# A change to a kernel

A Trainium2 kernel in raw Bass. Each change is traced through the code before it is run; then its result is given, and at the end why.

## The inputs

From the reference program:

~~~python
D_MODEL = 1024
BATCH = 1
SEQ = 512
DEPTH = 1
HEAD_DIM = 64
DSA_HEADS = 8
DSA_Q_RANK = 256
DSA_KV_RANK = 128
IDX_HEADS = 4
IDX_DIM = 64
DSA_TOPK_MAX = 256
MOBA_HEADS = 8
MOBA_BLOCK = 256
MOBA_TOPK = 3
D_FF = 2816
N_MOD = 9
DSA_Q_CHUNK = 128
MOBA_Q_CHUNK = 16
EPS = 1e-6
DSA_WIDTH = DSA_HEADS * HEAD_DIM
MOBA_WIDTH = MOBA_HEADS * HEAD_DIM
IN_SPLITS = (DSA_Q_RANK, DSA_KV_RANK, IDX_DIM, IDX_HEADS, MOBA_WIDTH, MOBA_WIDTH, MOBA_WIDTH, D_MODEL, D_MODEL)
IN_WIDTH = DSA_Q_RANK + DSA_KV_RANK + IDX_DIM + IDX_HEADS + 3 * MOBA_WIDTH + 2 * D_MODEL
kernel_name = "hybrid_dsa_moba_macaron_adaln"
_drawn_inputs = setup_inputs
def setup_inputs(seed: int = 0) -> dict:
    key = jax.random.key(seed)
    ks = jax.random.split(key, 32)
    def nrm(k, shape, scale):
        return jax.random.normal(k, shape, jnp.float32) * scale
    def gain(k, shape):
        return 1.0 + 0.02 * jax.random.normal(k, shape, jnp.float32)
    L = DEPTH
    return {
        "x": nrm(ks[0], (BATCH, SEQ, D_MODEL), 1.0),
        "c": nrm(ks[1], (BATCH, D_MODEL), 1.0),
        "w_ada": nrm(ks[2], (L, D_MODEL, N_MOD * D_MODEL), 0.1 * D_MODEL ** -0.5),
        "b_ada": nrm(ks[3], (L, N_MOD * D_MODEL), 0.01),
        "g_ffn1": gain(ks[4], (L, D_MODEL)),
        "w1_ffn1": nrm(ks[5], (L, D_MODEL, D_FF), D_MODEL ** -0.5),
        "w3_ffn1": nrm(ks[6], (L, D_MODEL, D_FF), D_MODEL ** -0.5),
        "w2_ffn1": nrm(ks[7], (L, D_FF, D_MODEL), D_FF ** -0.5),
        "g_mix": gain(ks[8], (L, D_MODEL)),
        "w_in": nrm(ks[9], (L, D_MODEL, IN_WIDTH), D_MODEL ** -0.5),
        "g_cq": gain(ks[10], (L, DSA_Q_RANK)),
        "g_ckv": gain(ks[11], (L, DSA_KV_RANK)),
        "g_kidx": gain(ks[12], (L, IDX_DIM)),
        "b_kidx": nrm(ks[13], (L, IDX_DIM), 0.01),
        "w_uq": nrm(ks[14], (L, DSA_Q_RANK, DSA_HEADS, HEAD_DIM), DSA_Q_RANK ** -0.5),
        "w_qidx": nrm(ks[15], (L, DSA_Q_RANK, IDX_HEADS, IDX_DIM), DSA_Q_RANK ** -0.5),
        "w_uk": nrm(ks[16], (L, DSA_KV_RANK, DSA_HEADS, HEAD_DIM), DSA_KV_RANK ** -0.5),
        "w_uv": nrm(ks[17], (L, DSA_KV_RANK, DSA_HEADS, HEAD_DIM), DSA_KV_RANK ** -0.5),
        "w_proj_dsa": nrm(ks[18], (L, DSA_WIDTH, D_MODEL), DSA_WIDTH ** -0.5),
        "w_proj_moba": nrm(ks[19], (L, MOBA_WIDTH, D_MODEL), MOBA_WIDTH ** -0.5),
        "w_out": nrm(ks[20], (L, D_MODEL, D_MODEL), D_MODEL ** -0.5),
        "g_ffn2": gain(ks[21], (L, D_MODEL)),
        "w1_ffn2": nrm(ks[22], (L, D_MODEL, D_FF), D_MODEL ** -0.5),
        "w3_ffn2": nrm(ks[23], (L, D_MODEL, D_FF), D_MODEL ** -0.5),
        "w2_ffn2": nrm(ks[24], (L, D_FF, D_MODEL), D_FF ** -0.5),
        "g_final": gain(ks[25], (D_MODEL,)),
    }
def setup_inputs(seed=0):
    import zlib
    import numpy as np
    out = dict(_drawn_inputs(seed))
    spreads = {}
    factors = {'g_ffn1': 2.668, 'g_ckv': 8.0, 'b_kidx': 2.989, 'g_ffn2': 7.078, 'g_final': 2.799}
    for name, (base, spread) in spreads.items():
        noise = np.random.default_rng([zlib.crc32(name.encode()), seed]).standard_normal(out[name].shape)
        drawn = base * np.exp(spread * noise) if base else spread * noise
        out[name] = __import__('jax').numpy.asarray(drawn.astype(out[name].dtype))
    for name, factor in factors.items():
        out[name] = (out[name] * factor).astype(out[name].dtype)
    return out
~~~

## The kernel

This version passes the check below. Parts that the changes do not touch are left out, as marked.

~~~python
from contextlib import ExitStack
import concourse.bass as bass
from concourse import mybir
F32 = mybir.dt.float32
F32R = mybir.dt.float32r
ALU = mybir.AluOpType
ACT = mybir.ActivationFunctionType
AX = mybir.AxisListType
P = 128
SEQ = 512
D_MODEL = 1024
D_FF = 2816
HEADS = 8
HEAD_DIM = 64
IDX_HEADS = 4
TOPK = 128
EPS = 1e-6
KD = D_MODEL // P
KF = D_FF // P
KH = KF // 2
QT = SEQ // P
HP = HEADS // 2
N_MOD = 9
RAW = 4
SPL = 2
U_UP = [0, 108]
U_DOWN = [44, 152]
U_LAT = 60
U_QKV = 64
U_GATE = 76
U_MERGE = 92
U_OUT = 100
# ... lines 33 to 40 stand in the diff
def build_layer(nc, x_in, c_in, w_ada, b_ada, g_ffn1, w1_ffn1, w3_ffn1, w2_ffn1, g_mix, w_in, g_cq, g_ckv,
                g_kidx, b_kidx, w_uq, w_qidx, w_uk, w_uv, w_proj_dsa, w_proj_moba, w_out, g_ffn2, w1_ffn2,
                w3_ffn2, w2_ffn2, g_final, out):
    ctx = ExitStack()
    with ctx:
        base = -(-nc.sbuf_base // 64) * 64
        def at(name, shape, offset, dt=F32):
            return nc.alloc_sbuf_tensor_at(name, [P] + shape, dt, offset=base + offset)
# ... lines 49 to 51 left out
        xT = at("xT", [KD, SEQ], 45056)
        h_hi = at("h_hi", [KD, SEQ], 61440, F32R)
        h_lo = at("h_lo", [KD, SEQ], 77824, F32R)
        big = 94208
        g_hi = at("g_hi", [KF, SEQ], big, F32R)
        g_lo = at("g_lo", [KF, SEQ], big + 45056, F32R)
# ... lines 58 to 64 stand in the diff
        dv = at("dv", [QT, SEQ], big + 16384)
        qi = at("qi", [2, SEQ], big + 24576)
        ki = at("ki", [SEQ], big + 28672)
# ... lines 68 to 86 left out
        s_uv = at("s_uv", [SEQ], big + 92160)
        lat_r = at("lat_r", [2, SEQ], big + 108544)
        kn = at("kn", [QT, P], big + 112640)
# ... lines 90 to 97 stand in the diff
        cols = at("cols", [P], msc + 1024)
        rows = at("rows", [P], big + 81920)
        ada_acc = at("ada_acc", [2, P], msc + 1536)
        mods = at("mods", [N_MOD * KD], msc + 2560)
        c_act = at("c_act", [KD], msc + 2880)
        a_mul = at("a_mul", [3, KD], msc + 2944)
        o_mul = at("o_mul", [3, KD], msc + 3072)
        stats = at("stats", [QT, 6], msc + 3200)
        mean = at("mean", [QT, 2], msc + 3328)
        k_rstd = at("k_rstd", [QT, 2], msc + 3392)
        widx = at("widx", [QT, IDX_HEADS], msc + 3456)
# ... lines 109 to 114 stand in the diff
            return ctx.enter_context(nc.semaphore(name))
        s_in = sem("s_in")
        s_rows = sem("s_rows")
        raw_in = [sem(f"raw_in{r}") for r in range(RAW)]
        hi_done = sem("hi_done")
        lo_done = sem("lo_done")
        unit_done = sem("unit_done")
        silu_done = sem("silu_done")
        g_done = sem("g_done")
# ... lines 124 to 150 stand in the diff
        xt_psum = sem("xt_psum")
        mod_done = sem("mod_done")
# ... lines 153 to 183 left out
        mg_y = sem("mg_y")
        yhi_done = sem("yhi_done")
# ... lines 186 to 191 stand in the diff
        def ktiles(w):
            return w.rearrange("(k p) n -> p k n", p=P)
# ... lines 194 to 197 left out
        w_ada_v = ktiles(w_ada[0])
# ... lines 199 to 203 left out
        def split(u):
            return u + 1 + RAW
# ... lines 206 to 220 left out
        def split_lo(dve, u4, j, nk):
            dve.wait_ge(hi_done, 4 * u4 + j + 1)
            nc.vector.tensor_tensor(w_lo[j % SPL][:, 0:nk * P], raw[j][:, 0:nk * P],
                                    w_hi[j % SPL][:, 0:nk * P].bitcast(F32), ALU.subtract).then_inc(lo_done, 1)
# ... lines 225 to 227 left out
        def lo_u(dve, u):
            if u < N_UNITS:
                split_lo(dve, u // 4, u % 4, nk_of(u))
        def mm3(bank, j, kk, rhs_hi, rhs_lo, start, stop):
            hi = w_hi[j % SPL][:, kk * P:(kk + 1) * P]
            lo = w_lo[j % SPL][:, kk * P:(kk + 1) * P]
            nc.tensor.matmul(ps[:, bank, :], hi, rhs_hi, start=start, stop=False)
            nc.tensor.matmul(ps[:, bank, :], hi, rhs_lo, start=False, stop=False)
            return nc.tensor.matmul(ps[:, bank, :], lo, rhs_hi, start=False, stop=stop)
        def unit(bank, j, rhs_hi, rhs_lo, nk=KD, k0=0, start=True, stop=True):
            for kk in range(nk):
# ... lines 239 to 293 stand in the diff
                    load_cols(sp, U_UP[f] + 4 * i + j, j, w_up[f][j % 2], i * (2 * P) + (j // 2) * P, 0, KD)
            with sp.Fori(0, KD // 2) as i:
                for j in range(4):
                    load_cols(sp, U_DOWN[f] + 4 * i + j, j, w_dn[f], i * (2 * P) + (j // 2) * P, (j % 2) * KH, KH)
        def pe_ada(pe, n, slot):
# ... lines 299 to 329 stand in the diff
            split_hi(act, U_UP[f] // 4 + i + (jp == 1), (2 * jp + 2) % 4, nk)
            act.wait_ge(unit_done, u + 1 + SPL)
            act.wait_ge(g_done, pair + 1)
            nc.scalar.activation(tmp[:, jp, :], ps[:, 2 * jp, :], ACT.Silu).then_inc(silu_done, 1)
            split_hi(act, U_UP[f] // 4 + i + (jp == 1), (2 * jp + 3) % 4, nk)
            act.wait_ge(g_done, pair + 1 + 2)
            nc.scalar.activation(g_hi[:, bass.ds(2 * i + jp, 1), :], tmp[:, 2 + jp:3 + jp, :],
                                 ACT.Copy).then_inc(ghi_done, 1)
            if f == 0:
# ... lines 339 to 345 stand in the diff
            for q in (2, 3):
                split_lo(dve, U_UP[f] // 4 + i + (jp == 1), (2 * jp + q) % 4, nk)
            dve.wait_ge(silu_done, pair + 1)
            dve.wait_ge(unit_done, U_UP[f] + 4 * i + 2 * jp + 2 + SPL)
            nc.vector.tensor_tensor(tmp[:, 2 + jp, :], tmp[:, jp, :], ps[:, 2 * jp + 1, :],
                                    ALU.mult).then_inc(g_done, 1)
            dve.wait_ge(ghi_done, pair + 1)
            nc.vector.tensor_tensor(g_lo[:, bass.ds(2 * i + jp, 1), :], tmp[:, 2 + jp:3 + jp, :],
                                    g_hi[:, bass.ds(2 * i + jp, 1), :].bitcast(F32), ALU.subtract).then_inc(glo_done, 1)
        def pairs(eng, f, step):
            with eng.Fori(0, KF // 2 - 1) as i:
                step(eng, f, i, 0, KD)
                step(eng, f, i, 1, KD)
            step(eng, f, KF // 2 - 1, 0, KD)
            step(eng, f, KF // 2 - 1, 1, KH)
# ... lines 361 to 369 stand in the diff
        def dve_down(dve, f):
            if f == 0:
# ... lines 372 to 396 stand in the diff
        block = ctx.enter_context(nc.Block())
        @block.sync
        def _(sp):
            for r, src in ((R_BADA, b_ada), (R_G1, g_ffn1), (R_GM, g_mix), (R_G2, g_ffn2), (R_CQ, g_cq), (R_CKV, g_ckv),
                           (R_C, c_in)):
                v = src[0].rearrange("(r n) -> r n", n=P)
                sp.dma_start(rows[r:r + v.shape[0], :], v).then_inc(s_rows, 16)
            sp.dma_start(rows[R_GF:R_GF + KD, :], g_final.rearrange("(r n) -> r n", n=P)).then_inc(s_rows, 16)
            for r, src in ((R_GK, g_kidx), (R_BK, b_kidx)):
                for half in range(2):
# ... lines 407 to 415 stand in the diff
            for q in range(4):
                load_cols(sp, U_QKV + q, q, w_in_v, QKV_COL + q * P, 0, KD)
            sp.wait_ge(unit_done, done(U_LAT - 1))
            sp.dma_start(s_uq[:], w_uq[0].rearrange("(k p) h d -> p k (h d)", p=P)).then_inc(small_in, 16)
            sp.dma_start(s_qidx[:], w_qidx[0].rearrange("(k p) h d -> p k (h d)", p=P)).then_inc(small_in, 16)
            sp.dma_start(s_uk[:], w_uk[0].rearrange("p h d -> p (h d)")).then_inc(small_in, 16)
            sp.dma_start(s_uv[:], w_uv[0].rearrange("p h d -> p (h d)")).then_inc(small_in, 16)
            with sp.Fori(0, 6) as i:
                for j in range(4):
                    load_cols(sp, U_QKV + 4 + 4 * i + j, j, w_in_v, i * (4 * P) + (QKV_COL + (4 + j) * P), 0, KD)
            for q in range(KD):
                load_unit(sp, U_MERGE + q, q % 4, w_pd_v[:, :, q * P:(q + 1) * P], w_pm_v[:, :, q * P:(q + 1) * P], KD)
# ... lines 428 to 439 stand in the diff
            pe.sem_inc(ada_used, 2)
            pe.wait_ge(s_rows, 16 * 12)
            pe.wait_ge(const_done, 2)
            nc.tensor.transpose(ps[:, B_MOD, 0:N_ROWS], rows[0:N_ROWS, :], ident[0:N_ROWS, 0:N_ROWS]).then_inc(cols_psum, 1)
            pe.wait_ge(s_in, 16 * QT)
            for k in range(KD):
                bank = (0, 1, 2, 3)[k % 4]
                if k >= 4:
                    pe.wait_ge(x_done, k - 3)
# ... lines 449 to 478 stand in the diff
            nc.tensor.matmul(ps[:, 4, :], ones[:, :], lat_sq[:, 0, :], start=True, stop=False)
            nc.tensor.matmul(ps[:, 4, :], ones[:, :], lat_sq[:, 1, :], start=False, stop=True).then_inc(lat_psum, 1)
            nc.tensor.matmul(ps[:, 6, :], ones[:, :], lat_sq[:, 2, :], start=True, stop=True).then_inc(lat_psum, 1)
            pe.wait_ge(evac, 4)
            for t in range(QT):
                last = nc.tensor.transpose(ps[:, 7, t * 68:(t + 1) * 68], kiw[0:68, t * P:(t + 1) * P], ident[0:68, 0:68])
            last.then_inc(lat_psum, 1)
# ... lines 486 to 488 left out
            for t in range(QT):
                last = nc.tensor.transpose(ps[:, 7, t * P:(t + 1) * P], kn[:, t, :], ident[:, :])
            last.then_inc(kn_psum, 1)
            pe.wait_ge(small_in, 64)
            for n in range(14):
# ... lines 494 to 496 left out
                if n < 6:
                    for r in range(2):
                        w = s_qidx[:, r, n * P:(n + 1) * P] if n < 2 else s_uq[:, r, (n - 2) * P:(n - 1) * P]
                        last = nc.tensor.matmul(ps[:, bank, :], w, cq[:, r, :], start=r == 0, stop=r == 1)
                elif n < 10:
                    last = nc.tensor.matmul(ps[:, bank, :], s_uk[:, (n - 6) * P:(n - 5) * P], ckv[:, :], start=True, stop=True)
                else:
                    last = nc.tensor.matmul(ps[:, bank, :], ckv[:, (n - 10) * P:(n - 9) * P], s_uv[:, :], start=True, stop=True)
# ... lines 505 to 508 left out
            for t in range(QT):
# ... lines 510 to 514 left out
                for hp in range(HP):
                    last = nc.tensor.transpose(ps[:, bank, hp * P:(hp + 1) * P], mvT[:, hp, t * P:(t + 1) * P], ident[:, :])
# ... lines 517 to 541 left out
            def transposes(n):
# ... lines 543 to 546 left out
                for s in range(c + 1):
                    last = nc.tensor.transpose(ps[:, B_T[n % 2], s * P:(s + 1) * P], prob[:, n % 3, s * P:(s + 1) * P], ident[:, :])
                last.then_inc(pt_psum, 1)
            def values(n):
# ... lines 551 to 556 left out
                for s in range(c + 1):
                    last = nc.tensor.matmul(ps[64 * e:64 * e + 64, B_O[pair % 2], c * P:(c + 1) * P],
# ... lines 559 to 568 left out
            for q in range(KD):
# ... lines 570 to 572 left out
                for half in range(2):
                    for kk in range(HP):
                        tile = (1 - half) * HP + kk
                        pe.wait_ge(olo_done, 2 * HP if half == 0 else HP)
                        last = mm3(2 * (q % 2) + half, q, half * HP + kk, h_hi[:, tile, :], h_lo[:, tile, :], kk == 0, kk == HP - 1)
                last.then_inc(unit_done, 1)
            for q in range(KD):
                u = U_OUT + q
                pe.wait_ge(lo_done, split(u))
                if q < 4:
                    pe.wait_ge(mg_free, 2 * KD if q >= 2 else 2 * KD - 2)
                else:
                    pe.wait_ge(x_done, 2 * KD + q - 3)
                for kk in range(KD):
                    if q == 0:
                        pe.wait_ge(ylo_done, kk + 1)
                    last = mm3(q % 4, u, kk, y_hi[:, kk, :], y_lo[:, kk, :], kk == 0, kk == KD - 1)
# ... lines 590 to 612 stand in the diff
            def copy_out(u, dst, func=ACT.Copy, scale=1.0):
                act.wait_ge(unit_done, done(u))
                nc.scalar.activation(dst, ps[:, u % 4, :], func, scale=scale).then_inc(evac, 1)
            lat = [cq[:, 0, :], cq[:, 1, :], ckv[:, :], kiw[:, :]]
            for q in range(16):
                u = U_LAT + q
# ... lines 619 to 632 left out
            for c in range(1, QT):
                for h in range(IDX_HEADS):
# ... lines 635 to 639 left out
                    nc.scalar.activation(relu[:, n % 3, 0:(c + 1) * P], ps[:, 4 + n % 3, 0:(c + 1) * P], ACT.Relu,
                                         scale=(IDX_HEADS * 64) ** -0.5).then_inc(is_relu, 1)
# ... lines 642 to 651 left out
            def exps(n):
                c = steps[n][3]
                act.wait_ge(m_done, n + 1)
                nc.scalar.activation(prob[:, n % 3, 0:(c + 1) * P], prob[:, n % 3, 0:(c + 1) * P], ACT.Exp,
                                     bias=nmax[:, n % 4, :], accum_out=psumq[:, n % 4, :]).then_inc(e_done, 1)
# ... lines 657 to 663 left out
            def o_high(pair):
                act.wait_ge(pv_done, 8 * (pair + 1))
                nc.scalar.activation(h_hi[:, pair, :], ps[:, B_O[pair % 2], :], ACT.Copy).then_inc(ohi_done, 1)
# ... lines 667 to 673 left out
            for q in range(KD):
                hi_u(act, U_MERGE + q + 2)
# ... lines 676 to 722 stand in the diff
            dve_h(dve, 1)
            for q in range(4):
                lo_u(dve, U_LAT + q + 2)
            lo_u(dve, U_QKV + 2)
            lo_u(dve, U_QKV + 3)
            dve.wait_ge(lat_psum, 1)
            nc.vector.tensor_scalar(lat_r[:, 0, :], ps[:, 4, :], 1.0 / 256, EPS, ALU.mult, ALU.add).then_inc(lat_dve, 1)
            dve.wait_ge(lat_psum, 2)
            nc.vector.tensor_scalar(lat_r[:, 1, :], ps[:, 6, :], 1.0 / 128, EPS, ALU.mult, ALU.add).then_inc(lat_dve, 1)
            dve.wait_ge(lat_psum, 3)
            nc.vector.tensor_copy(kw[:, :, :], ps[:, 7, 0:QT * 68].rearrange("p (t n) -> p t n", t=QT)).then_inc(lat_dve, 1)
# ... lines 734 to 745 left out
            for t in range(QT):
                for half in range(2):
                    last = nc.vector.tensor_scalar(kn[:, t, 64 * half:64 * half + 64], kw[:, t, 0:64], mean[:, t, 0:1],
# ... lines 749 to 844 left out
            for q in range(KD):
                lo_u(dve, U_MERGE + q + 2)
                dve.wait_ge(unit_done, done(U_MERGE + q))
                m = mrg[:, q % 2]
                nc.vector.tensor_tensor(m[:, 0, :], ps[:, 2 * (q % 2), :], gate[:, q, :], ALU.mult).then_inc(mg_free, 1)
                nc.vector.tensor_tensor(m[:, 1, :], ps[:, 2 * (q % 2) + 1, :], gate[:, KD + q, :], ALU.mult).then_inc(mg_free, 1)
                dve.wait_ge(mg_free, 2 * q + 2)
                nc.vector.tensor_tensor(m[:, 2, :], m[:, 0, :], m[:, 1, :], ALU.add).then_inc(mg_y, 1)
# ... lines 853 to 882 stand in the diff
                for r, m in enumerate((4, 2)):
                    pool.wait_ge(step, at_ + r + 1)
                    nc.gpsimd.tensor_tensor(a[:, 0:m, :], a[:, 0:m, :], a[:, m:2 * m, :], ALU.add).then_inc(step, 1)
                pool.wait_ge(step, at_ + 3)
                if wait_last is not None:
# ... lines 888 to 907 stand in the diff
            nc.gpsimd.affine_select(out=dist[:, :], in_=dist[:, :], compare_op=ALU.is_ge, fill=MASKED, base=SEQ - P,
                                    pattern=[[-1, SEQ]], channel_multiplier=1).then_inc(dist_done, 1)
            for r, src in enumerate((cq[:, 0, :], cq[:, 1, :], ckv[:, :])):
                pool.wait_ge(evac, r + 1)
                nc.gpsimd.tensor_tensor(lat_sq[:, r, :], src, src, ALU.mult).then_inc(lsq_done, 1)
            pool.wait_ge(is_acc, 3 * IDX_HEADS)
            for c in range(1, QT):
# ... lines 915 to 923 stand in the diff
def kernel(**inputs):
    import numpy as _np
# ... lines 926 to 938 left out
~~~

## The check

Each version is built for the chip and then run in the instruction-level simulator with its race detector on. The run must end, and the outputs must be finite and agree with the reference within bounds. A version can fail by a data race, a semaphore race, a deadlock, NaN or inf, wrong values, a read of memory that it has not written, or a refusal by the build. The simulator fills memory that was never written with NaN and refuses most reads of bytes that still belong to an earlier tile. The race detector takes semaphore waits and drains, with what follows from them, as order. Queue order serves between TensorE's matmuls and transposes, except in the row-tile case below; on another engine it does not order a compute instruction's write after an earlier compute instruction's read, whatever the distance. It also counts as data races, when nothing orders them, two engines on one PSUM bank and 32-partition quadrant, reads included; two matmuls from different row tiles of one tiling mode into one bank and quadrant; and two Pool instructions in which different Q7 cores both read or both write the same 16 partitions, the cores being counted from each operand's start partition. A wait on an engine's compute instruction covers its earlier compute instructions. Most reads of SBUF or PSUM bytes last written under another tensor's name are refused, padding included.

## Change 1, to the kernel above

~~~diff
--- before.py
+++ after.py
@@ -33,8 +33,9 @@
 QKV_COL = 452
 R_BADA, R_G1, R_GM, R_G2, R_GF, R_CQ, R_CKV, R_C, R_GK, R_BK = 0, 72, 80, 88, 96, 104, 106, 107, 115, 116
 N_ROWS = 117
-ADA_FIRST = 20
-ADA_DVE = 8
+ADA_FIRST = 2 * KD
+ADA_GROUPS = 4
+N_ADA = N_MOD * KD - ADA_FIRST
 MASKED = -1.0e30
 FUTURE = -3.0e38
 TAKEN = -3.3e38
@@ -58,7 +59,7 @@
         tmp = at("tmp", [4, SEQ], big + 90112)
         nrm = at("nrm", [4, SEQ], big + 81920)
         ada = at("ada", [4, KD, P], big + 98304)
-        ada0 = at("ada0", [ADA_FIRST, KD, P], big)
+        ada0 = at("ada0", [ADA_GROUPS, KD, 4 * P], big)
         x_tok = at("x_tok", [QT, D_MODEL], big + 98304)
         dq = at("dq", [HP, SEQ], big)
         dk = at("dk", [HP, SEQ], big + 8192)
@@ -90,8 +91,8 @@
         y_hi = at("y_hi", [KD, SEQ], big + 38912, F32R)
         y_lo = at("y_lo", [KD, SEQ], big + 55296, F32R)
         mrg = at("mrg", [2, 3, SEQ], big)
-        out_tok = at("out_tok", [QT, D_MODEL], big)
-        fin = at("fin", [2, SEQ], big + 16384)
+        out_tok = at("out_tok", [QT, D_MODEL], big + 98304)
+        fin = at("fin", [2, SEQ], 61440)
         msc = big + 114688
         ident = at("ident", [P], msc)
         ones = at("ones", [P], msc + 512)
@@ -109,6 +110,9 @@
         nmax = at("nmax", [4, 1], msc + 3520)
         psumq = at("psumq", [4, 1], msc + 3552)
         rsum = at("rsum", [4, 1], msc + 3584)
+        eps = at("eps", [1], msc + 3616)
+        warm = at("warm", [1], msc + 3648)
+        rtok = at("rtok", [QT], msc + 3680)
         ps = ctx.enter_context(nc.psum_tensor("ps", [P, 8, SEQ], F32))
         B_SUM, B_MOD = 4, 5
         def sem(name):
@@ -124,27 +128,24 @@
         ghi_done = sem("ghi_done")
         glo_done = sem("glo_done")
         x_done = sem("x_done")
-        sq_sem = sem("sq_sem")
+        sq_done = sem("sq_done")
+        acc_done = sem("acc_done")
         sum_done = sem("sum_done")
-        ms_done = sem("ms_done")
         sqrt_done = sem("sqrt_done")
         rstd_done = sem("rstd_done")
-        t_done = sem("t_done")
-        h32_done = sem("h32_done")
+        u_done = sem("u_done")
         hhi_done = sem("hhi_done")
         hlo_done = sem("hlo_done")
-        ada0_in = [sem(f"ada0_in{r}") for r in range(4)]
+        ada0_in = [sem(f"ada0_in{r}") for r in range(ADA_GROUPS)]
         ada_in = [sem(f"ada_in{r}") for r in range(4)]
         ada_step = sem("ada_step")
         ada_sum = sem("ada_sum")
         ada_used = sem("ada_used")
-        ada0_dve = sem("ada0_dve")
-        ada0_pool = sem("ada0_pool")
         ada0_sum = sem("ada0_sum")
         dve_ada = sem("dve_ada")
         const_done = sem("const_done")
         const_step = sem("const_step")
-        ada0_step = sem("ada0_step")
+        mod0_done = sem("mod0_done")
         cols_psum = sem("cols_psum")
         cols_done = sem("cols_done")
         cact_done = sem("cact_done")
@@ -186,6 +187,7 @@
         ylo_done = sem("ylo_done")
         fin_done = sem("fin_done")
         fin_psum = sem("fin_psum")
+        fin_tok = sem("fin_tok")
         fin_act = sem("fin_act")
         fin_dve = sem("fin_dve")
         s_out = sem("s_out")
@@ -239,55 +241,56 @@
                 last = mm3(bank, j, kk, rhs_hi[:, k0 + kk, :], rhs_lo[:, k0 + kk, :],
                            start and kk == 0, stop and kk == nk - 1)
             return last
-        def pool_square(pool, n, k):
-            pool.wait_ge(x_done, KD * n + k + 1)
-            if k == 0:
-                if n:
-                    pool.wait_ge(sum_done, n)
-                nc.gpsimd.tensor_tensor(tmp[:, 2, :], xT[:, 0, :], xT[:, 0, :], ALU.mult).then_inc(sq_sem, 1)
+        def act_square(act, n, k):
+            act.wait_ge(x_done, KD * n + k + 1)
+            if k >= 2:
+                act.wait_ge(acc_done, 6 * n + k - 1)
+            nc.scalar.activation(tmp[:, k % 2, :], xT[:, k, :], ACT.Square).then_inc(sq_done, 1)
+        def dve_square_sum(dve, n, k):
+            if not 1 <= k < KD - 1:
                 return
-            c = (2 * KD - 1) * n + 2 * k - 1
-            nc.gpsimd.tensor_tensor(tmp[:, 0, :], xT[:, k, :], xT[:, k, :], ALU.mult).then_inc(sq_sem, 1)
-            pool.wait_ge(sq_sem, c + 1)
-            nc.gpsimd.tensor_tensor(tmp[:, 2, :], tmp[:, 2, :], tmp[:, 0, :], ALU.add).then_inc(sq_sem, 1)
-            if k < KD - 1:
-                pool.wait_ge(sq_sem, c + 2)
+            dve.wait_ge(sq_done, KD * n + k + 1)
+            if k > 1:
+                dve.wait_ge(acc_done, 6 * n + k - 1)
+            nc.vector.tensor_tensor(tmp[:, 2, :], tmp[:, 2 if k > 1 else 0, :], tmp[:, k % 2, :], ALU.add)\
+                .then_inc(acc_done, 1)
         def pe_sum(pe, n):
-            pe.wait_ge(sq_sem, (2 * KD - 1) * (n + 1))
-            nc.tensor.matmul(ps[:, B_SUM, :], ones[:, :], tmp[:, 2, :], start=True, stop=True).then_inc(sum_done, 1)
+            pe.wait_ge(acc_done, 6 * (n + 1))
+            nc.tensor.matmul(ps[:, B_SUM, :], ones[:, :], tmp[:, 2, :], start=True, stop=False)
+            pe.wait_ge(sq_done, KD * (n + 1))
+            nc.tensor.matmul(ps[:, B_SUM, :], ones[:, :], tmp[:, (KD - 1) % 2, :], start=False, stop=True)\
+                .then_inc(sum_done, 1)
+        def act_warm(act, func):
+            act.wait_ge(const_done, 2)
+            nc.scalar.activation(warm[:, :], eps[:, :], func)
+        def act_sqrt(act, n):
+            act.wait_ge(sum_done, n + 1)
+            nc.scalar.activation(tmp[:, 3, :], ps[:, B_SUM, :], ACT.Sqrt, bias=eps[:, :], scale=1.0 / D_MODEL)\
+                .then_inc(sqrt_done, 1)
         def dve_rstd(dve, n):
-            dve.wait_ge(sum_done, n + 1)
-            nc.vector.tensor_scalar(tmp[:, 3, :], ps[:, B_SUM, :], 1.0 / D_MODEL, EPS, ALU.mult,
-                                    ALU.add).then_inc(ms_done, 1)
             dve.wait_ge(sqrt_done, n + 1)
             nc.vector.reciprocal(tmp[:, 3, :], tmp[:, 3, :]).then_inc(rstd_done, 1)
             dve.wait_ge(rstd_done, n + 1)
-        def act_sqrt(act, n):
-            act.wait_ge(ms_done, n + 1)
-            nc.scalar.activation(tmp[:, 3, :], tmp[:, 3, :], ACT.Sqrt).then_inc(sqrt_done, 1)
+        def dve_scaled(n, k):
+            nc.vector.scalar_tensor_tensor(nrm[:, k % 4, :], tmp[:, 3, :], a_mul[:, n, k:k + 1], xT[:, k, :],
+                                           ALU.mult, ALU.mult).then_inc(u_done, 1)
+        def dve_low(dve, n, k):
+            dve.wait_ge(hhi_done, KD * n + k + 1)
+            nc.vector.scalar_tensor_tensor(h_lo[:, k, :], nrm[:, k % 4, :], mods[:, 24 * n + k:24 * n + k + 1],
+                                           h_hi[:, k, :].bitcast(F32), ALU.add, ALU.subtract).then_inc(hlo_done, 1)
         def dve_h(dve, n):
             dve_rstd(dve, n)
-            def low(k):
-                dve.wait_ge(h32_done, KD * n + k + 1)
-                dve.wait_ge(hhi_done, KD * n + k + 1)
-                nc.vector.tensor_tensor(h_lo[:, k, :], nrm[:, 2 + k % 2, :], h_hi[:, k, :].bitcast(F32),
-                                        ALU.subtract).then_inc(hlo_done, 1)
-            for k in range(KD):
-                if k >= 2:
-                    dve.wait_ge(hhi_done, KD * n + k - 1)
-                nc.vector.tensor_tensor(nrm[:, k % 2, :], xT[:, k, :], tmp[:, 3, :], ALU.mult).then_inc(t_done, 1)
-                if k:
-                    low(k - 1)
-                dve.wait_ge(t_done, KD * n + k + 1)
-                nc.vector.tensor_scalar(nrm[:, 2 + k % 2, :], nrm[:, k % 2, :], a_mul[:, n, k:k + 1],
-                                        mods[:, 24 * n + k:24 * n + k + 1], ALU.mult, ALU.add).then_inc(h32_done, 1)
-            low(KD - 1)
+            dve_scaled(n, 0)
+            for k in range(1, KD):
+                dve_scaled(n, k)
+                dve_low(dve, n, k - 1)
+            dve_low(dve, n, KD - 1)
         def act_h(act, n):
             act_sqrt(act, n)
             for k in range(KD):
-                act.wait_ge(t_done, KD * n + k + 1)
-                nc.scalar.activation(h_hi[:, k, :], nrm[:, k % 2, :], ACT.Identity, bias=mods[:, 24 * n + k:24 * n + k + 1],
-                                     scale=a_mul[:, n, k:k + 1]).then_inc(hhi_done, 1)
+                act.wait_ge(u_done, KD * n + k + 1)
+                nc.scalar.activation(h_hi[:, k, :], nrm[:, k % 4, :], ACT.Identity,
+                                     bias=mods[:, 24 * n + k:24 * n + k + 1]).then_inc(hhi_done, 1)
         def sp_ffn(sp, f):
             with sp.Fori(0, KF // 2) as i:
                 for j in range(4):
@@ -299,31 +302,62 @@
             pe.wait_ge(ada_sum, n + 1)
             nc.tensor.matmul(ps[:, B_MOD, bass.ds(n + ADA_FIRST, 1)], ada_acc[:, slot, :], ones[:, 0:1],
                              start=True, stop=True).then_inc(ada_used, 1)
+        def pe_first_pair(pe, u, n, banks):
+            pe.wait_ge(lo_done, split(u + 1))
+            for kk in range(KD):
+                pe.wait_ge(hlo_done, KD * n + kk + 1)
+                for q in range(2):
+                    last = mm3(banks[q], u + q, kk, h_hi[:, kk, :], h_lo[:, kk, :], kk == 0, kk == KD - 1)
+                    if kk == KD - 1:
+                        last.then_inc(unit_done, 1)
         def pe_ffn(pe, f):
-            with pe.Fori(0, KF // 2) as i:
+            def up(i, j):
+                pe.wait_ge(lo_done, U_UP[f] + 4 * i + j + 1 + RAW)
+                if j % 2 == 0:
+                    pe.wait_ge(g_done, KF * f + 2 * i + j // 2 + 1)
+                unit(j, j, h_hi, h_lo).then_inc(unit_done, 1)
+            pe_first_pair(pe, U_UP[f], 2 * f, (0, 1))
+            for j in range(4):
+                if j >= 2:
+                    up(0, j)
+                if f == 0 and j:
+                    pe_ada(pe, j - 1, (j - 1) % 2)
+            with pe.Fori(1, KF // 2) as i:
                 for j in range(4):
-                    pe.wait_ge(lo_done, U_UP[f] + 4 * i + j + 1 + RAW)
-                    if j % 2 == 0:
-                        pe.wait_ge(g_done, KF * f + 2 * i + j // 2 + 1)
-                    for kk in range(KD):
-                        if j == 0:
-                            pe.wait_ge(hlo_done, KD * 2 * f + kk + 1)
-                        last = mm3(j, j, kk, h_hi[:, kk, :], h_lo[:, kk, :], kk == 0, kk == KD - 1)
-                    last.then_inc(unit_done, 1)
+                    up(i, j)
                     if f == 0:
-                        pe_ada(pe, 4 * i + j, j % 2)
-            with pe.Fori(0, KD // 2) as i:
+                        pe_ada(pe, 4 * i + j - 1, (j - 1) % 2)
+            if f == 0:
+                pe_ada(pe, 2 * KF - 1, 1)
+            def down(i, with_ada, tiles):
                 for j in range(4):
                     pe.wait_ge(lo_done, U_DOWN[f] + 4 * i + j + 1 + RAW)
                     if j % 2 == 0:
                         pe.wait_ge(g_done, KF * (f + 1) + 1)
                         pe.wait_ge(x_done, KD * (1 + 2 * f) + 2 * i + j // 2 - 1)
                     pe.wait_ge(glo_done, KF * f + KH * (j % 2 + 1))
-                    last = unit(j // 2, j, g_hi, g_lo, nk=KH, k0=KH * (j % 2), start=j % 2 == 0, stop=j % 2 == 1)
-                    last.then_inc(unit_done, 1)
-                    if f == 0 and j < 2:
-                        pe.wait_ge(mod_done, 4)
-                        pe_ada(pe, 2 * KF + 2 * i + j, j)
+                    unit(j // 2, j, g_hi, g_lo, nk=KH, k0=KH * (j % 2), start=j % 2 == 0, stop=j % 2 == 1)\
+                        .then_inc(unit_done, 1)
+                    if with_ada:
+                        pe.wait_ge(mod_done, 1)
+                        pe_ada(pe, 2 * KF + 4 * i + j, j % 2)
+                    if j in tiles:
+                        pe_token_major(pe, 2 * i + j // 2 - 1, (j // 2 + 1) % 2)
+            if f == 0:
+                with pe.Fori(0, KD // 2 - 1) as i:
+                    down(i, True, ())
+                down(KD // 2 - 1, False, ())
+            else:
+                down(0, False, (2,))
+                with pe.Fori(1, KD // 2) as i:
+                    down(i, False, (0, 2))
+                pe_token_major(pe, KD - 1, (KD - 1) % 2)
+        def pe_token_major(pe, d, slot):
+            pe.wait_ge(fin_done, d + 1)
+            pe.wait_ge(g_done, 2 * KF + 2)
+            for t in range(QT):
+                last = nc.tensor.transpose(ps[:, 2 + slot, t * P:(t + 1) * P], fin[:, slot, t * P:(t + 1) * P], ident[:, :])
+            last.then_inc(fin_psum, 1)
         def act_pair(act, f, i, jp, nk):
             u = U_UP[f] + 4 * i + 2 * jp
             pair = KF * f + 2 * i + jp
@@ -339,7 +373,8 @@
                 for j in (2 * jp, 2 * jp + 1):
                     act_ada(act, 4 * i + j + 4, j)
         def act_ada(act, n, slot):
-            act.wait_ge(ada_sum, n - 3)
+            if not isinstance(n, int) or n >= 4:
+                act.wait_ge(ada_sum, n - 3)
             act.dma_start(ada[:, slot], w_ada_v[:, :, bass.ds(n * P + ADA_FIRST * P, P)]).then_inc(ada_in[slot], 16)
         def dve_pair(dve, f, i, jp, nk):
             pair = KF * f + 2 * i + jp
@@ -361,9 +396,26 @@
         def act_down(act, f):
             for d in range(KD):
                 hi_u(act, U_DOWN[f] + 2 * d + 2)
+                if f == 0 and d < 4:
+                    act_ada(act, 2 * KF + 4 + 2 * d, (2 * d) % 4)
+                    act_ada(act, 2 * KF + 5 + 2 * d, (2 * d + 1) % 4)
+                if d == KD - 1:
+                    act_warm(act, ACT.Sqrt)
+                act_square(act, 1 + 2 * f, d)
+                if f:
+                    act_final(act, d)
                 hi_u(act, U_DOWN[f] + 2 * d + 3)
-                if f == 0 and d < 4:
-                    act_ada(act, 2 * KF + 4 + d, d)
+        def act_final(act, d):
+            if d >= 2:
+                act.wait_ge(fin_psum, d - 1)
+            nc.scalar.activation(fin[:, d % 2, :], xT[:, d, :], ACT.Copy, scale=cols[:, R_GF + d:R_GF + d + 1])\
+                .then_inc(fin_done, 1)
+            if d:
+                act_token_major(act, d - 1)
+        def act_token_major(act, d):
+            act.wait_ge(fin_psum, d + 1)
+            nc.scalar.activation(out_tok[:, :, d * P:(d + 1) * P], ps[:, 2 + d % 2, :].rearrange("p (t n) -> p t n", t=QT),
+                                 ACT.Copy).then_inc(fin_tok, 1)
         def residual(dve, n, d, bank):
             nc.vector.scalar_tensor_tensor(xT[:, d, :], ps[:, bank, :], o_mul[:, n, d:d + 1], xT[:, d, :],
                                            ALU.mult, ALU.add).then_inc(x_done, 1)
@@ -372,25 +424,26 @@
                 dve_gate(dve)
             for d in range(KD):
                 lo_u(dve, U_DOWN[f] + 2 * d + 2)
-                lo_u(dve, U_DOWN[f] + 2 * d + 3)
                 dve.wait_ge(unit_done, done(U_DOWN[f] + 2 * d + 1))
                 residual(dve, 2 * f, d, d % 2)
+                dve_square_sum(dve, 1 + 2 * f, d - 1)
+                lo_u(dve, U_DOWN[f] + 2 * d + 3)
         def dve_gate(dve):
             dve.wait_ge(ada_used, 2 + 2 * KF)
             nc.vector.tensor_tensor(mods[:, 16:24], ps[:, B_MOD, 16:24], cols[:, 16:24], ALU.add).then_inc(mod_done, 1)
-            dve.wait_ge(mod_done, 3)
+            dve.wait_ge(mod_done, 1)
             nc.vector.tensor_scalar(o_mul[:, 0, :], mods[:, 16:24], 0.5, 0.5, ALU.mult, ALU.add).then_inc(mod_done, 1)
-            dve.wait_ge(mod_done, 4)
+            dve.wait_ge(mod_done, 2)
         def dve_mods(dve):
             dve.wait_ge(ada_used, 2 + N_MOD * KD - ADA_FIRST)
             nc.vector.tensor_tensor(mods[:, 24:72], ps[:, B_MOD, 24:72], cols[:, 24:72], ALU.add).then_inc(mod_done, 1)
-            dve.wait_ge(mod_done, 5)
+            dve.wait_ge(mod_done, 3)
             nc.vector.tensor_scalar(o_mul[:, 1, :], mods[:, 40:48], 1.0, None, ALU.add).then_inc(mod_done, 1)
             nc.vector.tensor_scalar(o_mul[:, 2, :], mods[:, 64:72], 0.5, 0.5, ALU.mult, ALU.add).then_inc(mod_done, 1)
             for n, r in ((1, R_GM), (2, R_G2)):
                 nc.vector.scalar_tensor_tensor(a_mul[:, n, :], mods[:, 24 * n + 8:24 * n + 16], 1.0, cols[:, r:r + KD],
                                                ALU.add, ALU.mult).then_inc(mod_done, 1)
-            dve.wait_ge(mod_done, 9)
+            dve.wait_ge(mod_done, 7)
         steps = [(b, hp, e, c) for b in range(2) for hp in range(HP) for e in range(2) for c in range(QT)]
         NST = len(steps)
         B_S, B_T, B_O = (0, 1), (2, 3), (6, 7)
@@ -407,9 +460,11 @@
                     sp.dma_start(rows[r:r + 1, 64 * half:64 * half + 64], src).then_inc(s_rows, 16)
             for t in range(QT):
                 sp.dma_start(x_tok[:, t, :], x_in[0, t * P:(t + 1) * P, :]).then_inc(s_in, 16)
-            for r in range(4):
-                for t in range(5 * r, 5 * r + 5):
-                    sp.dma_start(ada0[:, t], w_ada_v[:, :, t * P:(t + 1) * P]).then_inc(ada0_in[r], 16)
+            for r in range(ADA_GROUPS):
+                for half in range(2):
+                    c = half * D_MODEL + r * 2 * P
+                    sp.dma_start(ada0[:, r, :, half * 2 * P:(half + 1) * 2 * P], w_ada_v[:, :, c:c + 2 * P])\
+                        .then_inc(ada0_in[r], 16)
             sp_ffn(sp, 0)
             for q in range(4):
                 load_cols(sp, U_LAT + q, q, w_in_v, q * P, 0, KD)
@@ -428,12 +483,10 @@
             for q in range(KD):
                 load_cols(sp, U_OUT + q, q % 4, w_out_v, q * P, 0, KD)
             sp_ffn(sp, 1)
-            for half in range(2):
-                for t in range(QT):
-                    sp.wait_ge(fin_act if t % 2 == 0 else fin_dve, 2 * half + t // 2 + 1)
-                    sp.dma_start(out[0, t * P:(t + 1) * P, half * 512:half * 512 + 512],
-                                 out_tok[:, t, half * 512:half * 512 + 512]).then_inc(s_out, 16)
-            sp.wait_ge(s_out, 16 * 2 * QT)
+            for t in range(QT):
+                sp.wait_ge(fin_act if t % 2 == 0 else fin_dve, t // 2 + 1)
+                sp.dma_start(out[0, t * P:(t + 1) * P, :], out_tok[:, t, :]).then_inc(s_out, 16)
+            sp.wait_ge(s_out, 16 * QT)
         @block.tensor
         def _(pe):
             pe.sem_inc(unit_done, SPL)
@@ -449,30 +502,29 @@
                 for t in range(QT):
                     last = nc.tensor.transpose(ps[:, bank, t * P:(t + 1) * P], x_tok[:, t, k * P:(k + 1) * P], ident[:, :])
                 last.then_inc(xt_psum, 1)
-            pe.wait_ge(cols_done, 1)
-            for n in range(ADA_FIRST):
-                if n < ADA_DVE:
-                    pe.wait_ge(ada0_dve, n + 1)
-                else:
-                    pe.wait_ge(ada0_pool, n + 1 - ADA_DVE)
-                last = nc.tensor.matmul(ps[:, B_MOD, n:n + 1], ada0[:, n, 0, :], ones[:, 0:1], start=True, stop=True)
-                if n == 15:
-                    last.then_inc(ada0_sum, 1)
-                    pe_sum(pe, 0)
-                    pe.wait_ge(mod_done, 1)
+            pe_sum(pe, 0)
+            for r in range(ADA_GROUPS):
+                pe.wait_ge(dve_ada, KD * (r + 1))
+                if r:
+                    pe.wait_ge(mod0_done, 3 * r)
+                for q in range(4):
+                    n = (q // 2) * KD + 2 * r + q % 2
+                    last = nc.tensor.matmul(ps[:, B_MOD, n:n + 1], ada0[:, r, KD - 1, q * P:(q + 1) * P], ones[:, 0:1],
+                                            start=True, stop=True)
+                last.then_inc(ada0_sum, 1)
+            pe.wait_ge(mod0_done, 3 * ADA_GROUPS)
             pe_ffn(pe, 0)
             pe_sum(pe, 1)
-            def single(u, first=False):
+            def single(u):
                 pe.wait_ge(lo_done, split(u))
                 if u >= U_LAT + 4:
                     pe.wait_ge(evac, u - U_LAT - 3)
                 for kk in range(KD):
-                    if first:
-                        pe.wait_ge(hlo_done, KD + kk + 1)
                     last = mm3(u % 4, u, kk, h_hi[:, kk, :], h_lo[:, kk, :], kk == 0, kk == KD - 1)
                 last.then_inc(unit_done, 1)
-            for q in range(4):
-                single(U_LAT + q, q == 0)
+            pe_first_pair(pe, U_LAT, 1, (0, 1))
+            single(U_LAT + 2)
+            single(U_LAT + 3)
             single(U_QKV)
             single(U_QKV + 1)
             pe.wait_ge(lsq_done, 3)
@@ -590,23 +642,32 @@
                 last.then_inc(unit_done, 1)
             pe_sum(pe, 2)
             pe_ffn(pe, 1)
-            pe_sum(pe, 3)
-            for k in range(KD):
-                pe.wait_ge(fin_done, k + 1)
-                for t in range(QT):
-                    last = nc.tensor.transpose(ps[:, 4 * (k // 4) + t, (k % 4) * P:(k % 4 + 1) * P],
-                                               fin[:, k % 2, t * P:(t + 1) * P], ident[:, :])
-                last.then_inc(fin_psum, 1)
+            pe.wait_ge(acc_done, 6 * 4)
+            pe.wait_ge(sq_done, KD * 4)
+            for t in range(QT):
+                nc.tensor.matmul(ps[:, B_SUM, t:t + 1], tmp[:, 2, t * P:(t + 1) * P], ones[:, 0:1], start=True, stop=False)
+                last = nc.tensor.matmul(ps[:, B_SUM, t:t + 1], tmp[:, (KD - 1) % 2, t * P:(t + 1) * P], ones[:, 0:1],
+                                        start=False, stop=True)
+            last.then_inc(sum_done, 1)
         @block.scalar
         def _(act):
             act.wait_ge(cols_done, 1)
             nc.scalar.activation(c_act[:, :], cols[:, R_C:R_C + KD], ACT.Silu).then_inc(cact_done, 1)
-            act.wait_ge(xt_psum, KD)
-            for n in range(4):
-                act.dma_start(ada[:, n], w_ada_v[:, :, (ADA_FIRST + n) * P:(ADA_FIRST + n + 1) * P]).then_inc(ada_in[n], 16)
+            for k in range(KD):
+                act.wait_ge(xt_psum, k + 1)
+                nc.scalar.activation(xT[:, k, :], ps[:, k % 4, :], ACT.Copy).then_inc(x_done, 1)
+                if k:
+                    act_square(act, 0, k - 1)
+            act_square(act, 0, KD - 1)
+            act_sqrt(act, 0)
             hi_u(act, 0)
             hi_u(act, 1)
-            act_h(act, 0)
+            for k in range(KD):
+                act.wait_ge(u_done, k + 1)
+                nc.scalar.activation(h_hi[:, k, :], nrm[:, k % 4, :], ACT.Identity, bias=mods[:, k:k + 1]).then_inc(hhi_done, 1)
+                if k == 3:
+                    for n in range(4):
+                        act_ada(act, n, n)
             pairs(act, 0, act_pair)
             act_down(act, 0)
             act_h(act, 1)
@@ -676,47 +737,58 @@
                 act.wait_ge(mg_y, q + 1)
                 nc.scalar.activation(y_hi[:, q, :], mrg[:, q % 2, 2, :], ACT.Copy).then_inc(yhi_done, 1)
             for q in range(KD):
+                if q == KD - 1:
+                    act_warm(act, ACT.Sqrt)
+                act_square(act, 2, q)
                 hi_u(act, U_OUT + q + 2)
             act_h(act, 2)
             pairs(act, 1, act_pair)
             act_down(act, 1)
-            act_sqrt(act, 3)
-            for half in range(2):
-                for t in (0, 2):
-                    act.wait_ge(fin_psum, 4 * half + 4)
-                    nc.scalar.activation(out_tok[:, t, half * 512:half * 512 + 512], ps[:, 4 * half + t, :],
-                                         ACT.Copy).then_inc(fin_act, 1)
+            act.wait_ge(sum_done, 4)
+            nc.scalar.activation(rtok[:, :], ps[:, B_SUM, 0:QT], ACT.Sqrt, bias=eps[:, :], scale=1.0 / D_MODEL)\
+                .then_inc(sqrt_done, 1)
+            act_token_major(act, KD - 1)
+            act.wait_ge(rstd_done, 4)
+            for t in (0, 2):
+                nc.scalar.activation(out_tok[:, t, :], out_tok[:, t, :], ACT.Copy, scale=rtok[:, t:t + 1]).then_inc(fin_act, 1)
         @block.vector
         def _(dve):
             dve.sem_inc(lo_done, RAW)
             dve.sem_inc(g_done, 2)
             dve.sem_inc(tk_step, 3)
+            nc.vector.memset(eps[:, :], EPS)
             nc.vector.memset(ones[:, :], 1.0).then_inc(const_done, 1)
             dve.wait_ge(cols_psum, 1)
             nc.vector.tensor_copy(cols[:, 0:N_ROWS], ps[:, B_MOD, 0:N_ROWS]).then_inc(cols_done, 1)
-            for k in range(KD):
-                dve.wait_ge(xt_psum, k + 1)
-                nc.vector.tensor_copy(xT[:, k, :], ps[:, k % 4, :]).then_inc(x_done, 1)
             dve.wait_ge(cact_done, 1)
-            n = 0
-            for t in range(ADA_DVE):
-                dve.wait_ge(ada0_in[t // 5], 80)
-                a = ada0[:, t]
-                nc.vector.tensor_tensor(a, a, c_act[:, :].unsqueeze(2).broadcast_to([P, KD, P]), ALU.mult).then_inc(dve_ada, 1)
-                for m in (4, 2, 1):
-                    n += 1
-                    dve.wait_ge(dve_ada, n)
-                    last = nc.vector.tensor_tensor(a[:, 0:m, :], a[:, 0:m, :], a[:, m:2 * m, :], ALU.add)
-                    last.then_inc(ada0_dve if m == 1 else dve_ada, 1)
-            dve.wait_ge(ada0_sum, 1)
-            nc.vector.tensor_tensor(mods[:, 0:16], ps[:, B_MOD, 0:16], cols[:, 0:16], ALU.add).then_inc(mod_done, 1)
-            dve.wait_ge(mod_done, 1)
-            nc.vector.scalar_tensor_tensor(a_mul[:, 0, :], mods[:, 8:16], 1.0, cols[:, R_G1:R_G1 + KD],
-                                           ALU.add, ALU.mult).then_inc(mod_done, 1)
-            dve.wait_ge(mod_done, 2)
-            lo_u(dve, 0)
-            lo_u(dve, 1)
-            dve_h(dve, 0)
+            for k in range(1, KD - 1):
+                dve_square_sum(dve, 0, k)
+            for r in range(ADA_GROUPS):
+                dve.wait_ge(ada0_in[r], 32)
+                nc.vector.tensor_scalar(ada0[:, r, 0, :], ada0[:, r, 0, :], c_act[:, 0:1], None, ALU.mult).then_inc(dve_ada, 1)
+                for k in range(1, KD):
+                    dve.wait_ge(dve_ada, KD * r + k)
+                    nc.vector.scalar_tensor_tensor(ada0[:, r, k, :], ada0[:, r, k, :], c_act[:, k:k + 1], ada0[:, r, k - 1, :],
+                                                   ALU.mult, ALU.add).then_inc(dve_ada, 1)
+                if r == 0:
+                    dve_rstd(dve, 0)
+                if r == 2:
+                    lo_u(dve, 0)
+                    lo_u(dve, 1)
+                dve.wait_ge(ada0_sum, r + 1)
+                k = 2 * r
+                nc.vector.tensor_tensor(mods[:, KD + k:KD + k + 2], ps[:, B_MOD, KD + k:KD + k + 2], cols[:, KD + k:KD + k + 2],
+                                        ALU.add).then_inc(mod0_done, 1)
+                nc.vector.tensor_tensor(mods[:, k:k + 2], ps[:, B_MOD, k:k + 2], cols[:, k:k + 2], ALU.add).then_inc(mod0_done, 1)
+                dve.wait_ge(mod0_done, 3 * r + 1)
+                nc.vector.scalar_tensor_tensor(a_mul[:, 0, k:k + 2], mods[:, KD + k:KD + k + 2], 1.0,
+                                               cols[:, R_G1 + k:R_G1 + k + 2], ALU.add, ALU.mult).then_inc(mod0_done, 1)
+                dve.wait_ge(mod0_done, 3 * r + 3)
+                for kk in range(k, k + 2):
+                    dve_scaled(0, kk)
+                    if kk:
+                        dve_low(dve, 0, kk - 1)
+            dve_low(dve, 0, KD - 1)
             pairs(dve, 0, dve_pair)
             dve_down(dve, 0)
             dve_mods(dve)
@@ -853,30 +925,25 @@
                 dve.wait_ge(yhi_done, q + 1)
                 nc.vector.tensor_tensor(y_lo[:, q, :], m[:, 2, :], y_hi[:, q, :].bitcast(F32), ALU.subtract).then_inc(ylo_done, 1)
             for q in range(KD):
-                lo_u(dve, U_OUT + q + 2)
                 dve.wait_ge(unit_done, done(U_OUT + q))
                 residual(dve, 1, q, q % 4)
+                dve_square_sum(dve, 2, q - 1)
+                lo_u(dve, U_OUT + q + 2)
             dve_h(dve, 2)
             pairs(dve, 1, dve_pair)
             dve_down(dve, 1)
-            dve_rstd(dve, 3)
-            for k in range(KD):
-                if k >= 2:
-                    dve.wait_ge(fin_psum, k - 1)
-                nc.vector.scalar_tensor_tensor(fin[:, k % 2, :], xT[:, k, :], cols[:, R_GF + k:R_GF + k + 1], tmp[:, 3, :],
-                                               ALU.mult, ALU.mult).then_inc(fin_done, 1)
-            for half in range(2):
-                for t in (1, 3):
-                    dve.wait_ge(fin_psum, 4 * half + 4)
-                    nc.vector.tensor_copy(out_tok[:, t, half * 512:half * 512 + 512], ps[:, 4 * half + t, :]).then_inc(fin_dve, 1)
+            dve.wait_ge(sqrt_done, 4)
+            nc.vector.reciprocal(rtok[:, :], rtok[:, :]).then_inc(rstd_done, 1)
+            dve.wait_ge(rstd_done, 4)
+            dve.wait_ge(fin_tok, KD)
+            for t in (1, 3):
+                nc.vector.tensor_scalar(out_tok[:, t, :], out_tok[:, t, :], rtok[:, t:t + 1], None, ALU.mult).then_inc(fin_dve, 1)
         @block.gpsimd
         def _(pool):
             nc.gpsimd.memset(ident[:, :], 1.0).then_inc(const_step, 1)
             pool.wait_ge(const_step, 1)
             nc.gpsimd.affine_select(out=ident[:, :], in_=ident[:, :], compare_op=ALU.is_equal, fill=0.0, base=0,
                                     pattern=[[-1, P]], channel_multiplier=1).then_inc(const_done, 1)
-            for k in range(KD):
-                pool_square(pool, 0, k)
             def column_tile(a, last_out, step, at_, wait_last=None):
                 nc.gpsimd.tensor_tensor(a, a, c_act[:, :].unsqueeze(2).broadcast_to([P, KD, P]), ALU.mult)\
                     .then_inc(step, 1)
@@ -888,20 +955,16 @@
                     pool.wait_ge(*wait_last)
                 return nc.gpsimd.tensor_tensor(last_out, a[:, 0, :], a[:, 1, :], ALU.add)
             pool.wait_ge(cact_done, 1)
-            for t in range(ADA_DVE, ADA_FIRST):
-                pool.wait_ge(ada0_in[t // 5], 80)
-                column_tile(ada0[:, t], ada0[:, t, 0, :], ada0_step, 3 * (t - ADA_DVE)).then_inc(ada0_pool, 1)
             def chunk(i, n, j, arrival):
                 pool.wait_ge(ada_in[j], arrival)
                 column_tile(ada[:, j], ada_acc[:, j % 2, :], ada_step, 3 * n, (ada_used, n + 1)).then_inc(ada_sum, 1)
             with pool.Fori(0, KF // 2) as i:
                 for j in range(4):
                     chunk(i, 4 * i + j, j, 16 * i + 16)
-            for d in range(KD):
-                if d % 2 == 0:
-                    for n in (2 * KF + d, 2 * KF + d + 1):
-                        chunk(0, n, n % 4, 16 * (n // 4) + 16)
-                pool_square(pool, 1, d)
+            with pool.Fori(0, KD // 2 - 1) as i:
+                for j in range(4):
+                    chunk(i, 2 * KF + 4 * i + j, j, 16 * i + (16 * KF // 2 + 16))
+            pool.wait_ge(x_done, 2 * KD)
             nc.gpsimd.iota(dist[:, :], pattern=[[1, SEQ]], base=P - SEQ, channel_multiplier=-1,
                            allow_small_or_imprecise_dtypes=True).then_inc(dist_done, 1)
             pool.wait_ge(dist_done, 1)
@@ -915,9 +978,6 @@
                 d = score[:, c - 1, c * P:(c + 1) * P]
                 nc.gpsimd.affine_select(out=d, in_=d, compare_op=ALU.is_ge, fill=FUTURE, base=0, pattern=[[-1, P]],
                                         channel_multiplier=1).then_inc(causal_done, 1)
-            for n in (2, 3):
-                for k in range(KD):
-                    pool_square(pool, n, k)
 _INS = ["x", "c", "w_ada", "b_ada", "g_ffn1", "w1_ffn1", "w3_ffn1", "w2_ffn1", "g_mix", "w_in", "g_cq", "g_ckv",
         "g_kidx", "b_kidx", "w_uq", "w_qidx", "w_uk", "w_uv", "w_proj_dsa", "w_proj_moba", "w_out", "g_ffn2",
         "w1_ffn2", "w3_ffn2", "w2_ffn2", "g_final"]
~~~

### Trace

1. The diff, in order.
   - Constants: ADA_FIRST goes from 20 to 16, with four ada0 groups.
   - Buffers: `ada0` is [4, 8, 512], `out_tok` is at big+98304, `fin` is at 61440, and `eps`, `warm` and `rtok` sit after `rsum`.
   - Semaphores: sq_done, acc_done, u_done, mod0_done and fin_tok come in; sq_sem, ms_done, t_done, h32_done, ada0_dve, ada0_pool and ada0_step go.
   - Squares move from Pool to ACT (tmp[0..1]) and DVE (tmp[2]). The sum is two matmuls in bank 4, and Sqrt takes its bias from eps.
   - h uses nrm[k%4]; `dve_scaled` and `dve_low` replace the old pair.
   - PE: the first two units are interleaved on banks 0 and 1, and pe_ada comes one unit later. Down takes 12 ada tiles for f=0 and token-major transposes into banks 2 and 3 for f=1.
   - act_ada, act_down, mod_done counts, SP loads and stores, the start-up code of PE, ACT and DVE, the tail and the Pool loops follow.

2. Space. `rtok` ends at msc+3696 = 208896+3696 = 212592 above the base; `rsum` ended at 212496. Against 208 KiB (212992) that leaves 400 bytes if the base adds only the reserve; the base itself is not printed. `ada0` ends at big+65536, below nrm at 81920. `out_tok` covers 98304..114688, ending exactly at msc.

3. Squares. Square k overwrites square k-2 after `act.wait_ge(acc_done, 6 * n + k - 1)`. For k=2 that is acc 1, the add that read tmp[0] and tmp[1]. For k=7 it is acc 6, the add of square 6. tmp[2] then holds squares 0..6 and tmp[1] holds square 7, and `pe_sum` waits 6(n+1) and 8(n+1) and adds both. ACT waits x_done for its own xT copy, so that same-engine read is ordered.

4. Does `s_uv` (big+92160, which is tmp[1]) land on square 7 of n=1? SP waits the last down unit, which precedes that square. Before it, however, SP loads U_QKV+3 into raw[3], whose previous tenant is U_LAT+3. The wait inside load_cols is left out, but DVE seeds lo_done with RAW for such a reuse. DVE splits U_LAT+3 after dve_h(1), hence after sum_done 2. Closed on that reading.

5. nrm reuse. DVE runs scaled0, scaled1, low0, scaled2, low1, scaled3, low2, scaled4. scaled4 overwrites what low0 read. low2 waited hhi 3, ACT's hhi 3 waited u_done 3 (scaled2), and that covers low0. The same chain holds for later k, and the start-up loop issues the same sequence.

6. Start-up modulation. Group r holds columns half·1024 + 256r, and n = 8(q//2) + 2r + q%2 matches. dve_ada reaches 8(r+1) per group. PE waits mod0_done 3r before rewriting bank 5, so DVE's reads of group r-1 are past. DVE waits ada0_sum r+1 before reading. dve_rstd(0) at r=0 needs sum_done 1, and pe_sum(0) precedes the groups on PE. No cycle.

7. Ada stream. Loads are 0..3, then 4..47 in the pairs, then 48..55 in act_down, which makes 56. PE uses 0..2 at i=0, 3..42 in the loop, 43 after it and 44..55 in three down trips; slot (j-1)%2 for n=3 is 1, correct. The Pool arrival for n=44 is 176+16 = 192, the twelfth load of slot 0. Could act_ada(55) hang at ada_sum 52? Chunk 51 needs ada_used 52, so pe_ada(49), which follows unit U_DOWN+5; ACT split that one at the end of d=1. It runs.

8. First pair. lo_done split(u+1) covers both weight slots; 60, 0 and 108 are even, so j%2 selects properly. Banks 0 and 1 accumulate separately. Their old readers, the residuals, precede the dve_h that hlo_done reports.

9. Token-major, f=1. down(0) does d=0 at j=2. Trips 1..3 do 2i-1 and 2i, then d=7 comes last. Bank 2+d%2 is rewritten after fin_done d+1, which covers act_token_major(d-2). fin[d%2] is rewritten after fin_psum d-1. `fin` lies on h_hi[0..1]; act_final(0) follows x_done 25, which follows a down unit, after every up unit's read on PE. PE's g_done 2KF+2 = 46 is the total, so banks 2 and 3 are drained.

10. The tail on ACT, in order:
   - `nc.scalar.activation(rtok[:, :], ps[:, B_SUM, 0:QT], ACT.Sqrt, ...)` with `.then_inc(sqrt_done, 1)`;
   - `act_token_major(act, KD - 1)`, which writes `out_tok[:, :, 896:1024]` for all four t and increments fin_tok to 8;
   - `act.wait_ge(rstd_done, 4)`;
   - for t in (0, 2), an activation that reads and rewrites `out_tok[:, t, :]`, all 1024 columns.

   Does rstd_done 4 put the copy of d=7 before that read? rstd_done 4 comes from DVE's reciprocal, which waited only `sqrt_done` 4. That increment belongs to ACT's Sqrt, issued before act_token_major(7). The Sqrt covers d=0..6 (all earlier on ACT), but not d=7. DVE's `dve.wait_ge(fin_tok, KD)` stands after the reciprocal, so it adds nothing to rstd_done, and it protects only t=1 and 3. ACT never waits fin_tok.

11. Does ACT's queue order serve instead? The check grants queue order between TensorE's matmuls and transposes, except in the row-tile case, and between compute instructions on another engine it counts waits and drains. The Trainium skill's Bass rules on same-engine waits aside, its VectorE page measures same-engine read-after-write without a semaphore as stale, and mentions the same for a ScalarE accumulator output feeding the next op. The activation at t=0 reads columns 896..1023 just written by the directly preceding ACT instruction, with nothing waiting for that write. It also overwrites them, so the write pair is unordered too.

12. Remaining places. SP stores after fin_act or fin_dve t//2+1, two per engine, and s_out 64 matches four DMAs. The final sums write [128,1] per t in bank 4, groups closed one after another. eps is covered by const_done through sum_done. mod_done counts 1, 2, 3 and 7 match two gate and five later increments. A Copy with a per-partition scale operand meets no rule stated against it.

13. Weighing. The counts, slots and bank handovers close. One access stays open on every schedule: ACT's in-place scaling of out_tok rows 0 and 2 after its own d=7 copy, since the wait taken there traces back to the Sqrt ahead of that copy. The forecast is a data race on out_tok, reported near the end of the run.

Verdict before the run: it fails with a data race (chance of passing: 14 in 100).

### Result

The version failed with a data race.

~~~text
RaceCondition: Single-core race (core 0)
READ(out_tok_97) without proper synchronization with prior op WRITE(out_tok_97) which is Activation instruction #591, but this READ is only synchronized with Activation instructions through #590.
Prior Instruction I-4755 : ACT Activation wait:S[fin_psum]>=8 out=[dt.float32@out_tok_97_set+896:[[4096, 128], [1024, 4], [1, 128]]] in=[dt.float32@ps_set+1536:[[4096, 128], [1, 512]], 0, 1, 0] func=ActivationFunctionType.Copy  update:S[fin_tok]++1
Current Instruction I-4757 : ACT Activation wait:S[rstd_done]>=4 out=[dt.float32@out_tok_97_set:[[4096, 128], [1, 1024]]] in=[dt.float32@out_tok_97_set:[[4096, 128], [1, 1024]], 0, dt.float32@rtok_117_set:[[4, 128], [1, 1]], 0] func=ActivationFunctionType.Copy  update:S[fin_act]++1
~~~

## Trying a fix

Steps 10 and 11 found it: I-4755 is the d=7 copy, instruction #591; I-4757 is the t=0 scaling, whose `rstd_done` wait covers ACT only through #590, the Sqrt. ACT needs its own `fin_tok` wait, as DVE already has for rows 1 and 3.

~~~diff
--- before.py
+++ after.py
@@ -750,4 +750,5 @@
             act_token_major(act, KD - 1)
             act.wait_ge(rstd_done, 4)
+            act.wait_ge(fin_tok, KD)
             for t in (0, 2):
                 nc.scalar.activation(out_tok[:, t, :], out_tok[:, t, :], ACT.Copy, scale=rtok[:, t:t + 1]).then_inc(fin_act, 1)
~~~

The eighth `fin_tok` increment belongs to the d=7 copy itself, so the wait orders both the read and the overwrite of rows 0 and 2 after it. All eight increments come from copies already issued on ACT, so no cycle arises, and no count or buffer changes. The remaining risk is wrong values, or a fault among the stores that the race hid; DVE's rows and SP's counts close on the printed lines. Chance of passing: 91 in 100.

The patched version passed the check.

The pass confirms that the `fin_tok` wait on ACT closes the reported pair and that the race hid no further fault from this check; the patched version was not run on a chip. It is a cure: both in-place scalings now follow the d=7 copy. DVE's reciprocal of `rtok` stays free to overlap that copy, and nothing of the change is given up. The printed tail shows no second place to mend.

## Why change 1 failed

The rule is the check's: on an engine other than TensorE, queue order alone does not order a read or an overwrite after an earlier write. Before the change the tail needed no such wait on ACT: DVE scaled into `fin` ahead of the transposes, and ACT never reread `out_tok`.

For the chip, the Trainium skill's VectorE page reports stale same-engine reads without a semaphore. This exact ACT pair was not run on a chip; harm there is possible, not shown.

The trace in hindsight. The forecast before the first run was right, and steps 10 and 11 decided it. Step 8 is wrong on one point: at u=0 the old readers of banks 0 and 1 are ACT's copies into `xT`, not residuals, and no `dve_h` runs there; `pe_sum(pe, 0)` covers those copies by its wait for `sq_done` 8, so the conclusion holds. Step 4 rested on the wait inside load_cols, which is left out, and step 2 on a base that is not printed. The patched version passed with those parts unchanged, which settles both doubts for the simulator.

To carry over. When an instruction on an engine other than TensorE rereads or overwrites what an earlier instruction of the same engine wrote, look for a wait or a drain between them, and trace a wait back to the instruction that raised it. A round trip through another engine covers only what the first engine had issued up to the instruction that started that round trip.
